# A change to a kernel

A Trainium2 kernel in Tile for eight cores. Each change is traced through the code before it is run; then its result is given, and at the end why.

## The inputs

From the reference program:

~~~python
D_MODEL = 2048
BATCH = 1
SEQ = 256
DEPTH = 1
ATTN_WIDTH = D_MODEL // 2
RWKV_WIDTH = D_MODEL - ATTN_WIDTH
ATTN_HEAD_DIM = 64
ATTN_HEADS = ATTN_WIDTH // (2 * ATTN_HEAD_DIM)
RWKV_HEAD_SIZE = 64
RWKV_HEADS = RWKV_WIDTH // RWKV_HEAD_SIZE
DECAY_LORA = 64
ICLR_LORA = 64
GATE_LORA = 160
D_FF = 5632
Q_BLOCK = 128
LN_EPS = 1e-5
ATTN_NORM_EPS = 1e-5
GN_EPS = 64e-5
ATTN_COLS = 3 * ATTN_WIDTH
RWKV_COLS = 3 * RWKV_WIDTH + DECAY_LORA + ICLR_LORA + GATE_LORA
IN_COLS = ATTN_COLS + RWKV_COLS
kernel_name = "hymba_diffattn_rwkv7_macaron_deepnorm"
~~~

The reference program's inputs, by name, type and shape, before any split over the cores:

~~~text
x: bfloat16 [1, 256, 2048]
ffn1_w_gate: bfloat16 [1, 2048, 5632]
ffn1_w_up: bfloat16 [1, 2048, 5632]
ffn1_w_down: bfloat16 [1, 5632, 2048]
ln1_g: bfloat16 [1, 2048]
ln1_b: bfloat16 [1, 2048]
w_in: bfloat16 [1, 2048, 6432]
lambda_q1: bfloat16 [1, 64]
lambda_k1: bfloat16 [1, 64]
lambda_q2: bfloat16 [1, 64]
lambda_k2: bfloat16 [1, 64]
attn_norm_g: bfloat16 [1, 128]
rwkv_mu: bfloat16 [1, 3360]
rwkv_w0: bfloat16 [1, 1024]
rwkv_w2: bfloat16 [1, 64, 1024]
rwkv_a0: bfloat16 [1, 1024]
rwkv_a2: bfloat16 [1, 64, 1024]
rwkv_g2: bfloat16 [1, 160, 1024]
rwkv_k_k: bfloat16 [1, 1024]
rwkv_k_a: bfloat16 [1, 1024]
rwkv_r_k: bfloat16 [1, 16, 64]
rwkv_gn_g: bfloat16 [1, 1024]
rwkv_gn_b: bfloat16 [1, 1024]
w_out: bfloat16 [1, 2048, 2048]
ln2_g: bfloat16 [1, 2048]
ln2_b: bfloat16 [1, 2048]
ffn2_w_gate: bfloat16 [1, 2048, 5632]
ffn2_w_up: bfloat16 [1, 2048, 5632]
ffn2_w_down: bfloat16 [1, 5632, 2048]
ln3_g: bfloat16 [1, 2048]
ln3_b: bfloat16 [1, 2048]
~~~

## The kernel

This version passes the check below. Parts that the changes do not touch are left out, as marked.

~~~python
import numpy as np
import ml_dtypes
import concourse.bass as bass
from concourse import mybir
DEBUG = None
GROUPS = [list(range(8))]
BF = mybir.dt.bfloat16
F32 = mybir.dt.float32
ACTF = mybir.ActivationFunctionType
ALU = mybir.AluOpType
AX = mybir.AxisListType
ALPHA = 2.0 ** 0.25
LN_EPS = 1e-5
GN_EPS = 64e-5
ATTN_EPS = 1e-5
LAMBDA_INIT = 0.2
ALL = ("core_a", "core_b", "hbm")
def input_shard_spec():
    spec = {}
    for n in ("ffn1", "ffn2"):
        spec[n + "_w_gate"] = (None, None, ALL)
        spec[n + "_w_up"] = (None, None, ALL)
        spec[n + "_w_down"] = (None, ALL, None)
    for n in ("w0", "a0", "k_k", "k_a", "gn_g", "gn_b", "r_k"):
        spec["rwkv_" + n] = (None, ALL) if n != "r_k" else (None, ALL, None)
    for n in ("w2", "a2", "g2"):
        spec["rwkv_" + n] = (None, None, ALL)
    return spec
# ... lines 29 to 40 left out
    names, off, cols = {}, 0, []
# ... lines 42 to 46 left out
def _bias_table():
    t = np.zeros((8, 128, 384), np.float64)
    q = np.arange(128)
    k = np.arange(256)
    for h in range(8):
        slope = 2.0 ** (-(h + 1))
        for half, (lo, n) in enumerate(((0, 128), (128, 256))):
            dist = (q[:, None] + 128 * half) - k[None, :n]
            t[h, :, lo:lo + n] = np.where(dist >= 0, -8.0 * slope * dist, -1e30)
    return t.astype(ml_dtypes.bfloat16)
def kernel(tc, ins, outs):
    nc = tc.nc
    V, S, P, T, SY = nc.vector, nc.scalar, nc.gpsimd, nc.tensor, nc.sync
    pid = nc.sync.partition_id()
    out = outs[0]
    def nosync(later, earlier):
        tc.add_manual_dep(later.ins, earlier.ins.name,
                          mybir.DependencyInfo(mybir.DependencyClass.NoSync, mybir.DependencyReason.DATA),
                          reason="order in bank")
# ... lines 66 to 71 left out
    with ExitStack() as es:
        cp = es.enter_context(tc.sbuf_pool(name="const", bufs=1))
# ... lines 74 to 76 left out
        def psum(shape, dt=F32, tag="sm"):
            return pp.tile(shape, dt, name="ps_" + tag, tag=tag, bufs=2 if tag == "sm" else 3)
        HT = ("ffa", "ffb")
        xtok = [ap.tile([128, 2048], BF, name="y", tag="y", bufs=2) for _ in range(2)]
        idt = cp.tile([128, 128], BF, name="idt")
        nc.scalar.dma_start(out=idt[:], in_=cdram[:, 0:128])
        cst = cp.tile([128, carr.shape[1]], BF, name="cst")
        C = {k: cst[:, o:o + n] for k, (o, n) in names.items()}
        C["ident"] = idt[:]
        inflight = []
        def ld(dst, src, depth=3):
            d = SY.dma_start(out=dst, in_=src)
            if len(inflight) >= depth:
                tc.add_manual_dep(d.ins, inflight[-depth].ins.name,
                                  mybir.DependencyInfo(mybir.DependencyClass.Sync, mybir.DependencyReason.DATA),
                                  reason="few loads in flight")
            inflight.append(d)
        lq = cp.tile([128, 4, 64], BF, name="lq")
        for j, nm in enumerate(("lambda_q1", "lambda_k1", "lambda_q2", "lambda_k2")):
            nc.gpsimd.dma_start(out=lq[:, j, :], in_=ins[nm][0].partition_broadcast(128))
        def load_x(q):
            for h in range(2):
                SY.dma_start(out=xtok[h][:, q * 512:(q + 1) * 512],
                             in_=ins["x"][0, 128 * h:128 * h + 128, q * 512:(q + 1) * 512])
        def load_gu(n, hook=None):
            gu = []
            for kk in range(8):
                if hook and kk % 2 == 0:
                    hook(kk // 2)
                t = wp.tile([128, 2, 1408], BF, name="wgu", tag="wgu", bufs=8)
# ... lines 107 to 117 left out
        def load_dn(n):
            ld_ = ld if n == "ffn2" else (lambda o, i_: SY.dma_start(out=o, in_=i_))
            wd = [wp.tile([128, 2048], BF, name="wdn", tag="wdn", bufs=6) for _ in range(6)]
            for f in range(2):
                fs = slice(1024 * f, 1024 * f + 1024)
                for j in range(6):
                    if j > 0:
                        ld_(wd[j][:, fs], ins[n + "_w_down"][0, j * 128 - 64:j * 128 + 64, fs])
                    else:
                        ld_(wd[j][64:128, fs], ins[n + "_w_down"][0, 0:64, fs])
            return wd
        gu1 = load_gu("ffn1", load_x)
        lngb = []
        for n in (1,):
            t = cp.tile([128, 2, 256], BF, name=f"ln{n}")
            for j, s in enumerate("gb"):
                nc.gpsimd.dma_start(
                    out=t[:, j, :],
                    in_=ins[f"ln{n}_{s}"][0].rearrange("(c f) -> c f", c=8).unsqueeze(1).to_broadcast([8, 16, 256]))
            lngb.append(t)
        xown = cp.tile([128, 2, 256], BF, name="xown")
        for h in range(2):
            SY.dma_start(out=xown[:, h, :],
                         in_=ins["x"][0, bass.ds(pid * 16 + 128 * h, 16), :].rearrange("t (c f) -> c t f", c=8))
        prow = cp.tile([16, 128], BF, name="prow")
        V.memset(prow[:], 0.0)
        cols = {}
        def prows(names_, src, eng=nc.gpsimd):
            j = len(cols)
            for n_, nm in enumerate(names_):
                cols[nm] = j + n_
            eng.dma_start(out=prow[j:j + len(names_), 0:src.shape[-1]], in_=src)
        mu = ins["rwkv_mu"]
        prows(["mu_r", "mu_k", "mu_v"],
              mu[0, 0:3072].rearrange("(a f) -> a f", a=3)[:, bass.ds(pid * 128, 128)], SY)
        prows(["mu_wa", "mu_g0"], mu[0, 3072:3328].rearrange("(a f) -> a f", a=2))
        prows(["mu_g1"], mu[:, 3328:3360])
        prows(["w0"], ins["rwkv_w0"][:, :])
        prows(["a0"], ins["rwkv_a0"][:, :])
        prows(["k_k"], ins["rwkv_k_k"][:, :])
        prows(["k_a"], ins["rwkv_k_a"][:, :])
        prows(["r_k"], ins["rwkv_r_k"][:].rearrange("o h k -> o (h k)"))
        wd1 = load_dn("ffn1")
        biast = cp.tile([128, 384], BF, name="biast")
# ... lines 162 to 165 left out
        def load_cols(lst):
            for nm, base in lst:
                t = wp.tile([128, 16, 128], BF, name="w_" + nm)
                for e in range(4):
                    ld(t[:, 4 * e:4 * e + 4, :],
                       win[512 * e:512 * e + 512, bass.ds(pid * 128 + base, 128)].rearrange("(k p) f -> p k f", p=128))
                wcol[nm] = t
        load_cols((("k", 4096), ("r", 3072), ("v", 5120)))
        wl = wp.tile([128, 16, 288], BF, name="wl")
        for e in range(4):
            ld(wl[:, 4 * e:4 * e + 4, :], win[512 * e:512 * e + 512, 6144:6432].rearrange("(k p) f -> p k f", p=128))
        lora2 = cp.tile([128, 128], BF, name="lora2")
        SY.dma_start(out=lora2[0:64, :], in_=ins["rwkv_w2"][0])
        SY.dma_start(out=lora2[64:128, :], in_=ins["rwkv_a2"][0])
        g2a = cp.tile([128, 128], BF, name="g2a")
        g2b = cp.tile([32, 128], BF, name="g2b")
        SY.dma_start(out=g2a[:], in_=ins["rwkv_g2"][0, 0:128, :])
        SY.dma_start(out=g2b[:], in_=ins["rwkv_g2"][0, 128:160, :])
        gnb = cp.tile([128, 2, 128], BF, name="gnb")
        SY.dma_start(out=gnb[:, 0, :], in_=ins["rwkv_gn_g"][0].partition_broadcast(128))
        SY.dma_start(out=gnb[:, 1, :], in_=ins["rwkv_gn_b"][0].partition_broadcast(128))
        ang = cp.tile([128, 128], BF, name="ang")
        SY.dma_start(out=ang[:], in_=ins["attn_norm_g"][0].partition_broadcast(128))
        for n in (2, 3):
            t = cp.tile([128, 2, 256], BF, name=f"ln{n}")
            for j, s in enumerate("gb"):
                SY.dma_start(
                    out=t[:, j, :],
                    in_=ins[f"ln{n}_{s}"][0].rearrange("(c f) -> c f", c=8).unsqueeze(1).to_broadcast([8, 16, 256]))
            lngb.append(t)
        load_cols((("aq", 0), ("ak", 1024), ("av", 2048)))
        wo = []
        for j in range(2):
            t = wp.tile([128, 2048], BF, name=f"wo{j}")
            for e in range(2):
                ld(t[:, 1024 * e:1024 * e + 1024], ins["w_out"][0, bass.ds(pid * 128 + 1024 * j, 128), 1024 * e:1024 * e + 1024])
            wo.append(t)
        avg = cp.tile([128, 128], F32, name="avg")
        nc.scalar.dma_start(out=avg[:], in_=adram[:])
        gu2 = load_gu("ffn2")
        wd2 = load_dn("ffn2")
        xT = [ap.tile([128, 16, 128], BF, name="xT", tag="xall", bufs=2) for _ in range(2)]
        xe = [None, None]
        for q in range(4):
            for h in range(2):
                ps = psum([128, 4, 128], BF, "sm")
                for k in range(4):
                    T.transpose(ps[:, k, :], xtok[h][:, (q * 4 + k) * 128:(q * 4 + k + 1) * 128], C["ident"])
                xe[h] = (V.tensor_copy if h else S.copy)(xT[h][:, q * 4:(q + 1) * 4, :], ps[:])
        with tc.issue_after(xe[0].ins), tc.issue_after(xe[1].ins):
            lt = cp.tile([128, 2, 64], F32, name="lt")
            V.tensor_tensor(lt[:, 0, :], lq[:, 0, :], lq[:, 1, :], ALU.mult)
            V.tensor_tensor(lt[:, 1, :], lq[:, 2, :], lq[:, 3, :], ALU.mult)
            ls = cp.tile([128, 2], F32, name="ls")
            V.tensor_reduce(ls[:], lt[:], axis=AX.X, op=ALU.add)
            le = cp.tile([128, 2], F32, name="le")
            S.activation(le[:], ls[:], ACTF.Exp)
            nlam = cp.tile([128, 1], F32, name="nlam")
# ... lines 224 to 227 left out
        def evac(o, i_):
            evac_flip[0] ^= 1
            if evac_flip[0]:
                V_last[0] = V.tensor_copy(o, i_)
            else:
                S_last[0] = S.copy(o, i_)
# ... lines 234 to 257 left out
        def evac2(e, o, i_):
            if e:
                V.tensor_copy(o, i_)
            else:
                S.copy(o, i_)
        def new_acc(h):
            return [psum([128, 4, 128], F32, HT[h]) for _ in range(3)]
        def swiglu_h(acc):
            sil = ap.tile([128, 6, 128], F32, name="sil", tag="sil", bufs=1)
            hT = ap.tile([128, 6, 128], BF, name="hT", tag="hT", bufs=2)
            S.activation(sil[64:128, 0:4, :], acc[0][0:64, :, :], ACTF.Silu)
            S.activation(sil[0:64, 1:5, :], acc[0][64:128, :, :], ACTF.Silu)
            S.activation(sil[64:128, 4:6, :], acc[1][0:64, 0:2, :], ACTF.Silu)
            S.activation(sil[0:64, 5, :], acc[1][64:128, 0, :], ACTF.Silu)
            V.tensor_tensor(hT[64:128, 0, :], sil[64:128, 0, :], acc[1][64:128, 1, :], ALU.mult)
            V.tensor_tensor(hT[:, 1:3, :], sil[:, 1:3, :], acc[1][:, 2:4, :], ALU.mult)
            V.tensor_tensor(hT[:, 3:6, :], sil[:, 3:6, :], acc[2][:, 0:3, :], ALU.mult)
            return hT
        def down(hT, wd, hooks={}):
            y = ap.tile([128, 2048], BF, name="y", tag="y", bufs=2)
            for fc in range(4):
                ps = psum([128, 512], F32, "sm")
                after = hooks[fc]() if fc in hooks else None
                for j in range(6):
                    sl = slice(0, 128) if j > 0 else slice(64, 128)
                    m = T.matmul(ps[:], hT[sl, j, :], wd[j][sl, fc * 512:(fc + 1) * 512], start=(j == 0), stop=(j == 5))
                    if j == 0 and after is not None:
                        nosync(m, after)
                evac(y[:, fc * 512:(fc + 1) * 512], ps[:])
            return y
        def a2a(y, h):
            r = ap.tile([128, 8, 256], BF, name="rcv", tag="rcv", bufs=2)
            with tc.collective(replica_groups=GROUPS, shared_outs=[r[:]], sems=1, stream=f"half{h}") as cc:
                inc = cc.remote_dma_broadcast_einops(r[:], y[:], remote_sem=cc.sems[0],
                                                     rearrange="R (S t) (c f) -> S (c t) R f", sizes=dict(c=8, t=16))
                cc.wait_inc(cc.sems[0], inc, acquire=[r[:]])
            return r
        def ag(src, h, last=False):
            r = ap.tile([128, 8, 256], BF, name="xall", tag="xall", bufs=2)
            with tc.collective(replica_groups=GROUPS, shared_outs=[r[:]], sems=1, stream=f"half{h}") as cc:
                if last:
                    inc = cc.remote_dma_broadcast_einops(r[:], src[:], remote_sem=cc.sems[0],
                                                         repeat="R (c t) f -> S (R t) c f", sizes=dict(c=8, t=16))
                else:
                    inc = cc.remote_dma_broadcast_einops(r[:], src[:], remote_sem=cc.sems[0], repeat="R p f -> S p R f")
                cc.wait_inc(cc.sems[0], inc, acquire=[r[:]])
            return r
        def ln(r, res, coef, gb, tg, last=False):
            hh_ = HT.index(tg)
            box = {}
            def stage1():
                ps = psum([128, 256], F32, tg)
                T.matmul(ps[:], resw[coef][:], res[:], start=True, stop=False)
                for s in range(8):
                    m = T.matmul(ps[:], C["ident"], r[:, s, :], start=False, stop=(s == 7))
                st = ap.tile([128, 8], F32, name="st", tag="st", bufs=2)
                s2 = ap.tile([128, 1], F32, name="st2", tag="st2", bufs=2)
                junk = ap.tile([128, 256], BF, name="junk", tag="junk", bufs=1)
                V.tensor_reduce(st[:, 0:1], ps[:], axis=AX.X, op=ALU.add)
                S.activation(junk[:], ps[:], ACTF.Square, accum_out=s2[:])
                box.update(ps=ps, st=st, s2=s2)
                return m
            def stage2():
                st, ps = box["st"], box["ps"]
                ps2 = psum([128, 4], F32, tg)
                T.matmul(ps2[:, 0:3], avg[:], epst[coef][:], start=True, stop=False)
                T.matmul(ps2[:, 0:1], avg[:], st[:, 0:1], start=False, stop=False)
                T.matmul(ps2[:, 2:3], navg[:], st[:, 0:1], start=False, stop=False)
                m = T.matmul(ps2[:, 1:2], avg[:], box["s2"][:], start=False, stop=True)
                V.tensor_copy(st[:, 2:5], ps2[:, 0:3])
                V.scalar_tensor_tensor(st[:, 5:6], st[:, 2:3], st[:, 4:5], st[:, 3:4], ALU.mult, ALU.add)
                P.tensor_tensor(st[:, 6:7], st[:, 5:6], mhalf[:, 0:1], ALU.pow)
                z = ap.tile([128, 256], F32, name="z", tag="z", bufs=2)
                V.scalar_tensor_tensor(z[:], ps[:], st[:, 2:3], gb[:, 0, :], ALU.subtract, ALU.mult)
                xb = ap.tile([128, 256], BF, name="xb", tag="xb", bufs=2)
                V.scalar_tensor_tensor(xb[:], z[:], st[:, 6:7], gb[:, 1, :], ALU.mult, ALU.add)
                box.update(z=z, xb=xb)
                return m
            def stage3():
                st, z, xb = box["st"], box["z"], box["xb"]
                if last:
                    return ag(xb, hh_, True), None
                pst = psum([128, 2, 128], BF, tg)
                for j in range(2):
                    T.transpose(pst[:, j, :], xb[:, j * 128:(j + 1) * 128], C["ident"])
                xt = ap.tile([128, 256], BF, name="xt", tag="xt", bufs=2)
                S_last[0] = S.copy(xt[:], pst[:].rearrange("p a b -> p (a b)"))
                xa = ag(xt, hh_)
                rs = ap.tile([128, 256], F32, name="resid", tag="resid", bufs=4)
                V_last[0] = V.scalar_tensor_tensor(rs[:], z[:], st[:, 6:7], gb[:, 1, :], ALU.mult, ALU.add)
                return xa, rs
            return stage1, stage2, stage3
        def ln_all(*a, **k):
            s1, s2, s3 = ln(*a, **k)
            s1()
            s2()
            return s3()
        def xall_ap(xa, k):
            c, j = divmod(k, 2)
            return xa[:, :, j * 128 + c * 16:j * 128 + c * 16 + 16]
        mhalf = cp.tile([128, 2], F32, name="mhalf")
        resw, epst = {}, {}
        ident32 = cp.tile([128, 128], F32, name="ident32")
        navg = cp.tile([128, 128], F32, name="navg")
        resid = []
        with tc.issue_after(xe[0].ins), tc.issue_after(xe[1].ins):
            V.memset(mhalf[:], -0.5)
            V.tensor_copy(ident32[:], C["ident"])
            for cf_ in (0.5, 1.0):
                w = cp.tile([128, 128], F32, name=f"resw{cf_}")
                V.tensor_scalar(w[:], ident32[:], ALPHA / cf_, None, ALU.mult)
                resw[cf_] = w
                e = cp.tile([128, 3], F32, name=f"epst{cf_}")
# ... lines 371 to 373 left out
        acc = {0: new_acc(0), 1: new_acc(1)}
        rhs1 = lambda k, h: xT[h][:, k, :]
        for k in range(12):
            for h in range(2):
                gateup(rhs1, gu1, h, acc, (k,))
        gateup(rhs1, gu1, 0, acc, range(12, 16), True)
        gateup(rhs1, gu1, 1, acc, range(12, 14))
        mid1 = lambda: gateup(rhs1, gu1, 1, acc, range(14, 16), True)
        rA = a2a(down(swiglu_h(acc[0]), wd1, {2: mid1}), 0)
        with tc.issue_after(V_last[0].ins), tc.issue_after(S_last[0].ins):
            V.tensor_scalar(navg[:], avg[:], -1.0, None, ALU.mult)
            for h in range(2):
                t = ap.tile([128, 256], F32, name="resid", tag="resid", bufs=4)
                S.copy(t[:], xown[:, h, :])
                resid.append(t)
        hB = swiglu_h(acc[1])
        l1, l2, l3 = ln(rA, resid[0], 0.5, lngb[0], HT[0])
        yB = down(hB, wd1, {2: l1, 3: l2})
        xa0, res0 = l3()
        rB = a2a(yB, 1)
        last_evac = [V_last[0], S_last[0]]
        hold = ExitStack()
# ... lines 396 to 399 left out
        prm = cp.tile([128, 16], F32, name="prm")
        V.tensor_copy(prm[:], pst_[:])
        pc = lambda nm, n=128: prm[0:n, cols[nm]:cols[nm] + 1]
        drv = cp.tile([128, 4], F32, name="drv")
        V.tensor_scalar(drv[:, 0:1], pc("w0"), 0.5, None, ALU.mult)
        V.tensor_scalar(drv[:, 1:2], pc("a0"), 0.5, None, ALU.mult)
        V.tensor_scalar(drv[:, 2:3], pc("k_a"), 0.5, None, ALU.mult)
        V.tensor_scalar(drv[:, 3:4], pc("k_a"), -0.5, 1.0, ALU.mult, ALU.add)
        w0h, a0h, kah, omka = (drv[:, j:j + 1] for j in range(4))
        ang8 = cp.tile([128, 128], F32, name="ang8")
        V.tensor_scalar(ang8[:], ang[:], 1.0 - LAMBDA_INIT, None, ALU.mult)
        hold.close()
        lraw = ap.tile([128, 3, 257], F32, name="lraw")
        raw = ap.tile([128, 3, 257], F32, name="raw")
        V.memset(lraw[:, :, 0:1], 0.0)
        V.memset(raw[:, :, 0:1], 0.0)
        qk = ap.tile([128, 2, 256], BF, name="qk")
        vat = ap.tile([128, 2, 128], BF, name="vat")
        KBZs = [ap.tile([128, 2, 2, 128], BF, name=f"KBZ{h}") for h in range(2)]
        for t in KBZs:
            P.memset(t[:], 0.0)
        Z0 = ap.tile([128, 128], BF, name="zst", tag="zst", bufs=3)
        V.memset(Z0[:], 0.0)
        state = [Z0]
        hook_dep = [None]
        def mm16(xa, o, w_of):
            for k in range(16):
                m = T.matmul(o.rearrange("p (r t) -> p r t", t=16), w_of(k), xall_ap(xa, k), start=(k == 0), stop=(k == 15))
                if k == 0 and hook_dep[0] is not None:
                    nosync(m, hook_dep[0])
                    hook_dep[0] = None
        def proj_rw(h, xa, hooks=()):
            tsl = slice(1 + 128 * h, 129 + 128 * h)
            b0 = psum([128, 3, 128], F32, HT[h])
            b1 = psum([128, 3, 128], F32, HT[h])
            hooks = list(hooks)
            for j, nm in enumerate("krv"):
                if hooks and j != 1:
                    hook_dep[0] = hooks.pop(0)()
                mm16(xa, b1[:, j, :], lambda k: wcol[nm][:, k, :])
            S.copy(raw[:, :, tsl], b1[:])
            for j, (lo, n) in enumerate(((0, 128), (128, 128), (256, 32))):
                mm16(xa, b0[0:n, j, :], lambda k: wl[:, k, lo:lo + n])
            V.tensor_copy(lraw[:, 0:2, tsl], b0[:, 0:2, :])
            V.tensor_copy(lraw[0:32, 2, tsl], b0[0:32, 2, :])
        def proj_at(h, xa):
            b2 = psum([128, 3, 128], F32)
            mm16(xa, b2[:, 0, :], lambda k: wcol["aq"][:, k, :])
            mm16(xa, b2[:, 1, :], lambda k: wcol["ak"][:, k, :])
            mm16(xa, b2[:, 2, :], lambda k: wcol["av"][:, k, :])
            S.copy(qk[:, :, 128 * h:128 * h + 128], b2[:, 0:2, :])
            vT = ap.tile([128, 128], BF, name="vT", tag="vT", bufs=1)
            V.tensor_copy(vT[:], b2[:, 2, :])
            pv = psum([128, 128], BF)
            T.transpose(pv[:], vT[:], C["ident"])
            S.copy(vat[:, h, :], pv[:])
        def attn(h):
            nk = 128 * (h + 1)
            boff = 0 if h == 0 else 128
            es_ = ap.tile([128, 2, 256], F32, name="es", tag="es", bufs=1)
            sm = ap.tile([128, 8], F32, name="asm", tag="asm", bufs=2)
            for m in range(2):
                ps = psum([128, 256], F32)
                sl = slice(64 * m, 64 * m + 64)
                T.matmul(ps[:, 0:nk], qk[sl, 0, 128 * h:128 * h + 128], qk[sl, 1, 0:nk], start=True, stop=False)
                T.matmul(ps[:, 0:nk], C["ident"], biast[:, boff:boff + nk], start=False, stop=True)
                V.tensor_reduce(sm[:, m:m + 1], ps[:, 0:nk], axis=AX.X, op=ALU.max)
                V.tensor_scalar(sm[:, 2 + m:3 + m], sm[:, m:m + 1], -0.125, None, ALU.mult)
                S.activation(es_[:, m, 0:nk], ps[:, 0:nk], ACTF.Exp, bias=sm[:, 2 + m:3 + m], scale=0.125,
                             accum_out=sm[:, 4 + m:5 + m])
            V.reciprocal(sm[:, 6:8], sm[:, 4:6])
            V.tensor_tensor(sm[:, 7:8], sm[:, 7:8], nlam[:], ALU.mult)
            pb = ap.tile([128, 256], BF, name="pb", tag="pb", bufs=1)
            V.tensor_scalar(es_[:, 1, 0:nk], es_[:, 1, 0:nk], sm[:, 7:8], None, ALU.mult)
            V.scalar_tensor_tensor(pb[:, 0:nk], es_[:, 0, 0:nk], sm[:, 6:7], es_[:, 1, 0:nk], ALU.mult, ALU.add)
            pst = psum([128, 2, 128], BF)
            pT = ap.tile([128, 2, 128], BF, name="pT", tag="pT", bufs=1)
            for j in range(h + 1):
                T.transpose(pst[:, j, :], pb[:, j * 128:(j + 1) * 128], C["ident"])
            S.copy(pT[:, 0:h + 1, :], pst[:, 0:h + 1, :])
            po = psum([128, 128], F32)
            for j in range(h + 1):
                T.matmul(po[:], pT[:, j, :], vat[:, j, :], start=(j == 0), stop=(j == h))
            sq = ap.tile([128, 128], F32, name="asq", tag="asq", bufs=1)
            sn = ap.tile([128, 4], F32, name="asn", tag="asn", bufs=2)
            V.tensor_scalar(sq[:], po[:], 2.0 ** 70, -(2.0 ** 70), ALU.min, ALU.max)
            S.activation(sq[:], sq[:], ACTF.Square, scale=2.0 ** -32, accum_out=sn[:, 0:1])
            V.tensor_scalar(sn[:, 1:2], sn[:, 0:1], 1.0 / 128, ATTN_EPS * 2.0 ** -64, ALU.mult, ALU.add)
            V.tensor_scalar(sn[:, 3:4], sn[:, 0:1], 2.0 ** 64, 2.0 ** -32, ALU.is_lt, ALU.mult)
            P.tensor_tensor(sn[:, 2:3], sn[:, 1:2], mhalf[:, 0:1], ALU.pow)
            V.tensor_tensor(sn[:, 2:3], sn[:, 2:3], sn[:, 3:4], ALU.mult)
            ob = ap.tile([128, 128], BF, name="aob", tag="aob", bufs=1)
            V.scalar_tensor_tensor(ob[:], po[:], sn[:, 2:3], ang8[:], ALU.mult, ALU.mult)
            pst2 = psum([128, 128], BF)
            T.transpose(pst2[:], ob[:], C["ident"])
            oT = ap.tile([128, 128], BF, name="oT", tag="oTa", bufs=2)
            S.copy(oT[:], pst2[:])
            return oT, ob
        psum_ = psum
        bc2 = lambda nm: C[nm].unsqueeze(1).to_broadcast([128, 2, C[nm].shape[1]])
        def rwkv(h):
            tmp = lambda shape, dt, nm, bufs=2: ap.tile(shape, dt, name=nm, tag="rw_" + nm, bufs=bufs)
            psum = lambda shape, dt: psum_(shape, dt, HT[h])
            KBZ = KBZs[h]
            cur = slice(1 + 128 * h, 129 + 128 * h)
            prv = slice(128 * h, 128 + 128 * h)
            ld = tmp([128, 3, 128], F32, "ld", 1)
            V.tensor_tensor(ld[:, 0:2, :], lraw[:, 0:2, prv], lraw[:, 0:2, cur], ALU.subtract)
            V.tensor_tensor(ld[0:32, 2, :], lraw[0:32, 2, prv], lraw[0:32, 2, cur], ALU.subtract)
            lsb = tmp([128, 128], BF, "lsb")
            lsg = tmp([128, 2, 128], F32, "lsg", 1)
            ls0 = tmp([128, 128], F32, "ls0", 1)
            V.scalar_tensor_tensor(ls0[:], ld[:, 0, :], pc("mu_wa"), lraw[:, 0, cur], ALU.mult, ALU.add)
            V.scalar_tensor_tensor(lsg[:, 0, :], ld[:, 1, :], pc("mu_g0"), lraw[:, 1, cur], ALU.mult, ALU.add)
            V.scalar_tensor_tensor(lsg[0:32, 1, :], ld[0:32, 2, :], pc("mu_g1", 32), lraw[0:32, 2, cur], ALU.mult, ALU.add)
            S.activation(lsb[0:64, :], ls0[0:64, :], ACTF.Tanh)
            V.tensor_copy(lsb[64:128, :], ls0[64:128, :])
            sg = tmp([128, 2, 128], BF, "sg")
            S.activation(lsg[:, 0, :], lsg[:, 0, :], ACTF.Tanh, scale=0.5)
            S.activation(lsg[0:32, 1, :], lsg[0:32, 1, :], ACTF.Tanh, scale=0.5)
            V.tensor_scalar(sg[:, 0, :], lsg[:, 0, :], 0.5, 0.5, ALU.mult, ALU.add)
            V.tensor_scalar(sg[0:32, 1, :], lsg[0:32, 1, :], 0.5, 0.5, ALU.mult, ALU.add)
            d = tmp([128, 3, 128], F32, "d", 1)
            V.tensor_tensor(d[:], raw[:, :, prv], raw[:, :, cur], ALU.subtract)
            krv = tmp([128, 3, 128], F32, "krv", 1)
            for j, nm in enumerate(("mu_k", "mu_r", "mu_v")):
                V.scalar_tensor_tensor(krv[:, j, :], d[:, j, :], pc(nm), raw[:, j, cur], ALU.mult, ALU.add)
            kf, rf, vf = (krv[:, j, :] for j in range(3))
            vb = tmp([128, 128], BF, "vb")
            S.copy(vb[:], vf)
            pw = psum([128, 128], F32)
            T.matmul(pw[:], lora2[0:64, :], lsb[0:64, :], start=True, stop=True)
            pa = psum([128, 128], F32)
            T.matmul(pa[:], lora2[64:128, :], lsb[64:128, :], start=True, stop=True)
            thw = tmp([128, 128], F32, "thw", 1)
            S.activation(thw[:], pw[:], ACTF.Tanh, bias=w0h, scale=0.5)
            tha = tmp([128, 128], F32, "tha")
            S.activation(tha[:], pa[:], ACTF.Tanh, bias=a0h, scale=0.5)
            lw = tmp([128, 128], F32, "lw", 1)
            cf = -0.5 * float(np.exp(-0.5))
            V.tensor_scalar(lw[:], thw[:], cf, cf, ALU.mult, ALU.add)
            cum = tmp([128, 128], F32, "cum", 1)
            V.tensor_tensor_scan(cum[:], C["reset"], lw[:], 0.0, ALU.mult, ALU.add)
            Pt = tmp([128, 2, 65], F32, "Pt")
            V.memset(Pt[:, :, 0:1], 1.0)
            S.activation(Pt[:, :, 1:65], cum[:].rearrange("p (c t) -> p c t", c=2), ACTF.Exp)
            iP = tmp([128, 128], F32, "iP")
            S.activation(iP[:], cum[:], ACTF.Exp, scale=-1.0)
            kk = tmp([128, 128], F32, "kk")
            V.tensor_scalar(kk[:], kf, pc("k_k"), None, ALU.mult)
            kk2 = tmp([128, 128], BF, "kk2", 1)
            S.activation(kk2[:], kk[:], ACTF.Square)
            pn = psum([128, 2], F32)
            T.matmul(pn[:], kk2[:], C["blkind"], start=True, stop=True)
            rt = tmp([128, 4], F32, "rt")
            V.tensor_scalar(rt[:, 0:2], pn[:], 1e-24, None, ALU.max)
# ... lines 556 to 558 left out
            rn = psum([128, 128], F32)
            T.matmul(rn[:], rtb[:].rearrange("p h k -> p (h k)"), ident32[:], start=True, stop=True)
            V.tensor_tensor(kk[:], kk[:], rn[:], ALU.mult)
            km = tmp([128, 128], F32, "km")
            V.tensor_scalar(km[:], tha[:], kah, omka, ALU.mult, ALU.add)
            V.tensor_tensor(km[:], km[:], kf, ALU.mult)
            bt = tmp([128, 128], F32, "bt")
            V.tensor_scalar(bt[:], tha[:], 0.5, 0.5, ALU.mult, ALU.add)
            V.tensor_tensor(bt[:], bt[:], kk[:], ALU.mult)
            AR = tmp([128, 2, 128], BF, "AR")
            c2 = lambda a: a.rearrange("p (c t) -> p c t", c=2)
            V.tensor_tensor(c2(AR[:, 0, :]), c2(kk[:]), Pt[:, :, 0:64], ALU.mult)
            V.tensor_tensor(c2(AR[:, 1, :]), c2(rf), Pt[:, :, 1:65], ALU.mult)
            Kt = tmp([128, 128], BF, "Kt")
            V.tensor_tensor(Kt[:], km[:], iP[:], ALU.mult)
            Bt = tmp([128, 128], BF, "Bt")
            V.tensor_tensor(Bt[:], bt[:], iP[:], ALU.mult)
            rk = tmp([128, 128], BF, "rk")
            V.scalar_tensor_tensor(rk[:], rf, pc("r_k"), km[:], ALU.mult, ALU.mult)
            KM = tmp([128, 2, 2, 128], BF, "KM")
            BX = tmp([128, 2, 3, 128], BF, "BX")
            BM = BX
            hs = lambda hh: slice(64 * hh, 64 * hh + 64)
            arv = lambda hh: AR[hs(hh), :, :].rearrange("p a t -> p (a t)")
            for hh in range(2):
                psb = psum([128, 384], F32)
                T.matmul(psb[:, 0:256], Bt[hs(hh), :], arv(hh), start=True, stop=True)
                T.matmul(psb[:, 256:384], AR[hs(hh), 0, :], Bt[hs(hh), :], start=True, stop=True)
                V.tensor_tensor(BX[:, hh, :, :].rearrange("p a t -> p (a t)"), psb[:], C["maskbx"], ALU.mult)
            for hh in range(2):
                psk = psum([128, 256], F32)
                T.matmul(psk[:], Kt[hs(hh), :], arv(hh), start=True, stop=True)
                V.tensor_tensor(KM[:, hh, :, :].rearrange("p a t -> p (a t)"), psk[:], C["maskk"], ALU.mult)
            V_ = tmp([128, 128], BF, "Vt")
            W = tmp([128, 2, 2, 64], BF, "W", 3)
            pst = psum([128, 4, 128], BF)
            for j, a in enumerate((Kt[:], Bt[:], vb[:], AR[:, 0, :])):
                T.transpose(pst[:, j, :], a, C["ident"])
            S.copy(V_[:], pst[:, 2, :])
            S.copy(W[:, :, 0, :], pst[:, 3, :].rearrange("p (h k) -> p h k", h=2))
            for c in range(2):
                rs_ = slice(64 * c, 64 * c + 64)
                S.copy(KBZ[rs_, c, :, :], pst[rs_, 0:2, :])
            pl = psum([128, 2, 64], F32)
            for hh in range(2):
                T.matmul(pl[:, hh, :], KM[:, hh, 0, :], V_[:, hs(hh)], start=True, stop=True)
            S.copy(W[:, :, 1, :], pl[:])
            X = [BX[:, hh, 2, :] for hh in range(2)]
            XT = [BM[:, hh, 0, :] for hh in range(2)]
            U0 = tmp([128, 128], BF, "U0")
            WA = tmp([128, 128], BF, "WA")
            for st_ in range(6):
                last = st_ == 5
                pq = None
                if not last:
                    pq = psum([128, 2, 2, 128], F32)
                    sq = tmp([128, 2, 2, 128], BF, "sq")
                    nX, nXT = [], []
                    for hh in range(2):
                        if st_ < 4:
                            T.matmul(pq[:, hh, 0, :], XT[hh], X[hh], start=True, stop=True)
                        T.matmul(pq[:, hh, 1, :], X[hh], XT[hh], start=True, stop=True)
                        o = slice(0 if st_ < 4 else 1, 2)
                        evac2(hh, sq[:, hh, o, :], pq[:, hh, o, :])
                        nX.append(sq[:, hh, 0, :])
                        nXT.append(sq[:, hh, 1, :])
                pw_ = psum([128, 2, 2, 64], F32)
                for hh in range(2):
# ... lines 627 to 630 left out
                if last:
                    S.copy(WA[:].rearrange("p (h k) -> p h k", h=2), pw_[:, :, 0, :])
                    V.tensor_scalar(U0[:].rearrange("p (h k) -> p h k", h=2), pw_[:, :, 1, :], -1.0, None, ALU.mult)
                else:
                    Wn = tmp([128, 2, 2, 64], BF, "W", 3)
                    evac2(st_ % 2, Wn[:], pw_[:])
                    W = Wn
                    X, XT = nX, nXT
            QT = tmp([128, 128], BF, "QT")
            psq = psum([128, 128], F32)
            for hh in range(2):
                T.matmul(psq[hs(hh), :], WA[:, hs(hh)], BM[:, hh, 1, :], start=True, stop=True)
            V.tensor_tensor(QT[:], AR[:, 1, :], psq[:], ALU.subtract)
            GT = tmp([128, 2, 128], BF, "GT")
            psg = psum([128, 2, 128], F32)
            for c in range(2):
                T.matmul(psg[:, c, :], WA[:], KBZ[:, c, 1, :], start=True, stop=True)
            V.tensor_tensor(GT[:], bc2("ident"), psg[:], ALU.subtract)
            zs = [state[0]]
            for c in range(2):
                psz = psum([128, 128], F32)
                T.matmul(psz[:], KBZ[:, c, 0, :], V_[:], start=True, stop=False)
                T.matmul(psz[:], KBZ[:, c, 1, :], U0[:], start=False, stop=False)
                T.matmul(psz[:], GT[:, c, :], zs[c][:], start=False, stop=True)
                zn = ap.tile([128, 128], BF, name="zst", tag="zst", bufs=3)
                V.scalar_tensor_tensor(zn[:], psz[:], Pt[:, c, 64:65], C["blkones"], ALU.mult, ALU.mult)
                zs.append(zn)
            state[0] = zs[2]
            yst = tmp([128, 2, 16], F32, "yst")
            yn = tmp([128, 128], F32, "yn", 1)
            py = psum([128, 128], F32)
            m0 = None
            for hh in range(2):
                m = T.matmul(py[:, hs(hh)], KM[:, hh, 1, :], V_[:, hs(hh)], start=(hh == 0), stop=False, skip_group_check=True)
                if hh:
                    nosync(m, m0)
                else:
                    m0 = m
                m = T.matmul(py[:, hs(hh)], BM[:, hh, 1, :], U0[:, hs(hh)], start=False, stop=False, skip_group_check=True)
                nosync(m, m0)
            for c in range(2):
                cs = slice(64 * c, 64 * c + 64)
                T.matmul(py[cs, :], QT[:, cs], zs[c][:], start=False, stop=True, skip_group_check=True)
            for hh in range(2):
                V.bn_stats(yst[:, hh, 0:6], py[:, hs(hh)])
                V.bn_aggr(yst[:, hh, 6:8], yst[:, hh, 0:6])
            V.tensor_scalar(yst[:, :, 8:9], yst[:, :, 7:8], GN_EPS, None, ALU.add)
            P.tensor_tensor(yst[:, :, 9:10], yst[:, :, 8:9], mhalf[:].unsqueeze(2), ALU.pow)
            for hh in range(2):
                V.tensor_scalar(yn[:, hs(hh)], py[:, hs(hh)], yst[:, hh, 6:7], yst[:, hh, 9:10], ALU.subtract, ALU.mult)
            V.tensor_tensor(yn[:], yn[:], gnb[:, 0, :], ALU.mult)
            V.tensor_tensor(yn[:], yn[:], gnb[:, 1, :], ALU.add)
            pbn = psum([128, 2], F32)
            T.matmul(pbn[:], rk[:], C["blkind"], start=True, stop=True)
            bon = tmp([128, 2], F32, "bon", 1)
            V.tensor_copy(bon[:], pbn[:])
            for hh in range(2):
                V.scalar_tensor_tensor(yn[:, hs(hh)], V_[:, hs(hh)], bon[:, hh:hh + 1], yn[:, hs(hh)], ALU.mult, ALU.add)
            pg = psum([128, 128], F32)
            T.matmul(pg[:], sg[:, 0, :], g2a[:], start=True, stop=False)
            T.matmul(pg[:], sg[0:32, 1, :], g2b[:], start=False, stop=True)
            ob = tmp([128, 128], BF, "ob", 1)
            V.tensor_tensor(ob[:], yn[:], pg[:], ALU.mult)
            pst2 = psum([128, 128], BF)
            T.transpose(pst2[:], ob[:], C["ident"])
            oT = ap.tile([128, 128], BF, name="oTr", tag="oTr", bufs=2)
            S.copy(oT[:], pst2[:])
            return oT, ob
        def wout(oa, orw):
            y = ap.tile([128, 2048], BF, name="y", tag="y", bufs=2)
            for fc in range(4):
                ps = psum([128, 512], F32, "sm")
                T.matmul(ps[:], oa[:], wo[0][:, fc * 512:(fc + 1) * 512], start=True, stop=False)
                T.matmul(ps[:], orw[:], wo[1][:, fc * 512:(fc + 1) * 512], start=False, stop=True)
                evac(y[:, fc * 512:(fc + 1) * 512], ps[:])
            return y
        dbg = DEBUG
        obs = [None, None]
        x2 = []
        def dump(h, oba, obr):
            if dbg in ("attn", "rwkv"):
                o = oba if dbg == "attn" else obr
                nc.sync.dma_start(out=out[0, 128 * h:128 * h + 128, 0:128], in_=o[:])
        m1, m2, m3 = ln(rB, resid[1], 0.5, lngb[0], HT[1])
        proj_rw(0, xa0)
        m1()
        m2()
        xa1, res1 = m3()
        xas = [xa0, xa1]
        oTr0, obr0 = rwkv(0)
        proj_at(0, xa0)
        oTa0, oba0 = attn(0)
        proj_rw(1, xa1)
        proj_at(1, xa1)
        x2.append(ln_all(a2a(wout(oTa0, oTr0), 0), res0, 1.0, lngb[1], HT[0]))
        oTr1, obr1 = rwkv(1)
        oTa1, oba1 = attn(1)
        x2.append(ln_all(a2a(wout(oTa1, oTr1), 1), res1, 1.0, lngb[1], HT[1]))
        dump(0, oba0, obr0)
        dump(1, oba1, obr1)
        rhs2 = lambda k, h: xall_ap(x2[h][0], k)
        fin = []
        acc2 = {h: new_acc(h) for h in range(2)}
        gateup(rhs2, gu2, 0, acc2, range(12))
        gateup(rhs2, gu2, 0, acc2, range(12, 16), True)
        gateup(rhs2, gu2, 1, acc2, range(14))
        mid2 = lambda: gateup(rhs2, gu2, 1, acc2, range(14, 16), True)
        rA = a2a(down(swiglu_h(acc2[0]), wd2, {2: mid2}), 0)
        fin.append(ln_all(rA, x2[0][1], 0.5, lngb[2], HT[0], last=True)[0])
        rB = a2a(down(swiglu_h(acc2[1]), wd2), 1)
        fin.append(ln_all(rB, x2[1][1], 0.5, lngb[2], HT[1], last=True)[0])
        if dbg in ("x1", "x2"):
            src = xas if dbg == "x1" else [x2[0][0], x2[1][0]]
            for h in range(2):
                nc.sync.dma_start(out=out[0, 128 * h:128 * h + 128, :], in_=src[h][:].rearrange("p r f -> p (r f)"))
        if dbg is None:
            for h in range(2):
                for e, eng in enumerate((nc.sync, nc.scalar)):
                    es_ = slice(64 * e, 64 * e + 64)
                    eng.dma_start(out=out[0, 128 * h + 64 * e:128 * h + 64 * e + 64, :],
                                  in_=fin[h][es_, :, :].rearrange("p c f -> p (c f)"))
~~~

## The check

Each version is built for the chip and then run in the instruction-level simulator with its race detector on. The run must end, and the outputs must be finite and agree with the reference within bounds. A version can fail by a data race, a semaphore race, a deadlock, NaN or inf, wrong values, a read of memory that it has not written, or a refusal by the build. The simulator fills memory that was never written with NaN and refuses most reads of bytes that still belong to an earlier tile. Tile gives a tile its slot at its first write; tiles of one tag take their slots in the order in which the code first writes them, while other ready work may be reordered; a deadlock over slots is found when the kernel is built.

## Change 1, to the kernel above

~~~diff
--- before.py
+++ after.py
@@ -170,10 +170,10 @@
                     ld(t[:, 4 * e:4 * e + 4, :],
                        win[512 * e:512 * e + 512, bass.ds(pid * 128 + base, 128)].rearrange("(k p) f -> p k f", p=128))
                 wcol[nm] = t
-        load_cols((("k", 4096), ("r", 3072), ("v", 5120)))
         wl = wp.tile([128, 16, 288], BF, name="wl")
         for e in range(4):
             ld(wl[:, 4 * e:4 * e + 4, :], win[512 * e:512 * e + 512, 6144:6432].rearrange("(k p) f -> p k f", p=128))
+        load_cols((("k", 4096), ("r", 3072), ("v", 5120)))
         lora2 = cp.tile([128, 128], BF, name="lora2")
         SY.dma_start(out=lora2[0:64, :], in_=ins["rwkv_w2"][0])
         SY.dma_start(out=lora2[64:128, :], in_=ins["rwkv_a2"][0])
@@ -401,6 +401,9 @@
         V.tensor_copy(prm[:], pst_[:])
         pc = lambda nm, n=128: prm[0:n, cols[nm]:cols[nm] + 1]
         drv = cp.tile([128, 4], F32, name="drv")
+        omu = cp.tile([128, 16], F32, name="omu")
+        V.tensor_scalar(omu[:], prm[:], -1.0, 1.0, ALU.mult, ALU.add)
+        om = lambda nm, n=128: omu[0:n, cols[nm]:cols[nm] + 1]
         V.tensor_scalar(drv[:, 0:1], pc("w0"), 0.5, None, ALU.mult)
         V.tensor_scalar(drv[:, 1:2], pc("a0"), 0.5, None, ALU.mult)
         V.tensor_scalar(drv[:, 2:3], pc("k_a"), 0.5, None, ALU.mult)
@@ -408,6 +411,10 @@
         w0h, a0h, kah, omka = (drv[:, j:j + 1] for j in range(4))
         ang8 = cp.tile([128, 128], F32, name="ang8")
         V.tensor_scalar(ang8[:], ang[:], 1.0 - LAMBDA_INIT, None, ALU.mult)
+        half = cp.tile([128, 1], F32, name="half")
+        V.memset(half[:], 0.5)
+        warm = cp.tile([128, 1], F32, name="warm")
+        S.activation(warm[:], drv[:, 0:1], ACTF.Exp, scale=0.0)
         hold.close()
         lraw = ap.tile([128, 3, 257], F32, name="lraw")
         raw = ap.tile([128, 3, 257], F32, name="raw")
@@ -433,17 +440,26 @@
             b0 = psum([128, 3, 128], F32, HT[h])
             b1 = psum([128, 3, 128], F32, HT[h])
             hooks = list(hooks)
+            def hook():
+                if hooks:
+                    hook_dep[0] = hooks.pop(0)()
+            for j, (lo, n) in enumerate(((0, 128), (128, 128), (256, 32))):
+                mm16(xa, b0[0:n, j, :], lambda k: wl[:, k, lo:lo + n])
+            lt1 = ap.tile([128, 3, 128], F32, name="lt1", tag="lt1", bufs=1)
+            V.tensor_copy(lraw[:, 0:2, tsl], b0[:, 0:2, :])
+            V.tensor_copy(lraw[0:32, 2, tsl], b0[0:32, 2, :])
+            for j, (nm, n) in enumerate((("mu_wa", 128), ("mu_g0", 128), ("mu_g1", 32))):
+                S.activation(lt1[0:n, j, :], b0[0:n, j, :], ACTF.Identity, scale=om(nm, n))
+            kt1 = ap.tile([128, 3, 128], F32, name="kt1", tag="kt1", bufs=1)
             for j, nm in enumerate("krv"):
-                if hooks and j != 1:
-                    hook_dep[0] = hooks.pop(0)()
+                hook()
                 mm16(xa, b1[:, j, :], lambda k: wcol[nm][:, k, :])
             S.copy(raw[:, :, tsl], b1[:])
-            for j, (lo, n) in enumerate(((0, 128), (128, 128), (256, 32))):
-                mm16(xa, b0[0:n, j, :], lambda k: wl[:, k, lo:lo + n])
-            V.tensor_copy(lraw[:, 0:2, tsl], b0[:, 0:2, :])
-            V.tensor_copy(lraw[0:32, 2, tsl], b0[0:32, 2, :])
+            for j, nm in enumerate(("mu_k", "mu_r", "mu_v")):
+                S.activation(kt1[:, j, :], b1[:, j, :], ACTF.Identity, scale=om(nm))
+            return lt1, kt1
         def proj_at(h, xa):
-            b2 = psum([128, 3, 128], F32)
+            b2 = psum([128, 3, 128], F32, "sm" if h == 0 else HT[1])
             mm16(xa, b2[:, 0, :], lambda k: wcol["aq"][:, k, :])
             mm16(xa, b2[:, 1, :], lambda k: wcol["ak"][:, k, :])
             mm16(xa, b2[:, 2, :], lambda k: wcol["av"][:, k, :])
@@ -497,43 +513,32 @@
             return oT, ob
         psum_ = psum
         bc2 = lambda nm: C[nm].unsqueeze(1).to_broadcast([128, 2, C[nm].shape[1]])
-        def rwkv(h):
+        def rwkv(h, lt1, kt1):
             tmp = lambda shape, dt, nm, bufs=2: ap.tile(shape, dt, name=nm, tag="rw_" + nm, bufs=bufs)
             psum = lambda shape, dt: psum_(shape, dt, HT[h])
             KBZ = KBZs[h]
             cur = slice(1 + 128 * h, 129 + 128 * h)
             prv = slice(128 * h, 128 + 128 * h)
-            ld = tmp([128, 3, 128], F32, "ld", 1)
-            V.tensor_tensor(ld[:, 0:2, :], lraw[:, 0:2, prv], lraw[:, 0:2, cur], ALU.subtract)
-            V.tensor_tensor(ld[0:32, 2, :], lraw[0:32, 2, prv], lraw[0:32, 2, cur], ALU.subtract)
             lsb = tmp([128, 128], BF, "lsb")
             lsg = tmp([128, 2, 128], F32, "lsg", 1)
             ls0 = tmp([128, 128], F32, "ls0", 1)
-            V.scalar_tensor_tensor(ls0[:], ld[:, 0, :], pc("mu_wa"), lraw[:, 0, cur], ALU.mult, ALU.add)
-            V.scalar_tensor_tensor(lsg[:, 0, :], ld[:, 1, :], pc("mu_g0"), lraw[:, 1, cur], ALU.mult, ALU.add)
-            V.scalar_tensor_tensor(lsg[0:32, 1, :], ld[0:32, 2, :], pc("mu_g1", 32), lraw[0:32, 2, cur], ALU.mult, ALU.add)
+            V.scalar_tensor_tensor(ls0[:], lraw[:, 0, prv], pc("mu_wa"), lt1[:, 0, :], ALU.mult, ALU.add)
             S.activation(lsb[0:64, :], ls0[0:64, :], ACTF.Tanh)
-            V.tensor_copy(lsb[64:128, :], ls0[64:128, :])
-            sg = tmp([128, 2, 128], BF, "sg")
-            S.activation(lsg[:, 0, :], lsg[:, 0, :], ACTF.Tanh, scale=0.5)
-            S.activation(lsg[0:32, 1, :], lsg[0:32, 1, :], ACTF.Tanh, scale=0.5)
-            V.tensor_scalar(sg[:, 0, :], lsg[:, 0, :], 0.5, 0.5, ALU.mult, ALU.add)
-            V.tensor_scalar(sg[0:32, 1, :], lsg[0:32, 1, :], 0.5, 0.5, ALU.mult, ALU.add)
-            d = tmp([128, 3, 128], F32, "d", 1)
-            V.tensor_tensor(d[:], raw[:, :, prv], raw[:, :, cur], ALU.subtract)
+            S.copy(lsb[64:128, :], ls0[64:128, :])
             krv = tmp([128, 3, 128], F32, "krv", 1)
             for j, nm in enumerate(("mu_k", "mu_r", "mu_v")):
-                V.scalar_tensor_tensor(krv[:, j, :], d[:, j, :], pc(nm), raw[:, j, cur], ALU.mult, ALU.add)
+                V.scalar_tensor_tensor(krv[:, j, :], raw[:, j, prv], pc(nm), kt1[:, j, :], ALU.mult, ALU.add)
             kf, rf, vf = (krv[:, j, :] for j in range(3))
             vb = tmp([128, 128], BF, "vb")
-            S.copy(vb[:], vf)
             pw = psum([128, 128], F32)
             T.matmul(pw[:], lora2[0:64, :], lsb[0:64, :], start=True, stop=True)
             pa = psum([128, 128], F32)
             T.matmul(pa[:], lora2[64:128, :], lsb[64:128, :], start=True, stop=True)
             thw = tmp([128, 128], F32, "thw", 1)
             S.activation(thw[:], pw[:], ACTF.Tanh, bias=w0h, scale=0.5)
-            tha = tmp([128, 128], F32, "tha")
+            kk2 = tmp([128, 128], BF, "kk2", 1)
+            S.activation(kk2[:], kf, ACTF.Square, scale=pc("k_k"))
+            tha = tmp([128, 128], F32, "tha", 1)
             S.activation(tha[:], pa[:], ACTF.Tanh, bias=a0h, scale=0.5)
             lw = tmp([128, 128], F32, "lw", 1)
             cf = -0.5 * float(np.exp(-0.5))
@@ -543,12 +548,10 @@
             Pt = tmp([128, 2, 65], F32, "Pt")
             V.memset(Pt[:, :, 0:1], 1.0)
             S.activation(Pt[:, :, 1:65], cum[:].rearrange("p (c t) -> p c t", c=2), ACTF.Exp)
-            iP = tmp([128, 128], F32, "iP")
+            iP = tmp([128, 128], F32, "iP", 1)
             S.activation(iP[:], cum[:], ACTF.Exp, scale=-1.0)
-            kk = tmp([128, 128], F32, "kk")
+            kk = tmp([128, 128], F32, "kk", 1)
             V.tensor_scalar(kk[:], kf, pc("k_k"), None, ALU.mult)
-            kk2 = tmp([128, 128], BF, "kk2", 1)
-            S.activation(kk2[:], kk[:], ACTF.Square)
             pn = psum([128, 2], F32)
             T.matmul(pn[:], kk2[:], C["blkind"], start=True, stop=True)
             rt = tmp([128, 4], F32, "rt")
@@ -559,12 +562,13 @@
             rn = psum([128, 128], F32)
             T.matmul(rn[:], rtb[:].rearrange("p h k -> p (h k)"), ident32[:], start=True, stop=True)
             V.tensor_tensor(kk[:], kk[:], rn[:], ALU.mult)
-            km = tmp([128, 128], F32, "km")
-            V.tensor_scalar(km[:], tha[:], kah, omka, ALU.mult, ALU.add)
+            km = tmp([128, 128], F32, "km", 1)
+            S.activation(km[:], tha[:], ACTF.Identity, scale=kah, bias=omka)
             V.tensor_tensor(km[:], km[:], kf, ALU.mult)
-            bt = tmp([128, 128], F32, "bt")
-            V.tensor_scalar(bt[:], tha[:], 0.5, 0.5, ALU.mult, ALU.add)
+            bt = tmp([128, 128], F32, "bt", 1)
+            S.activation(bt[:], tha[:], ACTF.Identity, scale=0.5, bias=half[:])
             V.tensor_tensor(bt[:], bt[:], kk[:], ALU.mult)
+            S.copy(vb[:], vf)
             AR = tmp([128, 2, 128], BF, "AR")
             c2 = lambda a: a.rearrange("p (c t) -> p c t", c=2)
             V.tensor_tensor(c2(AR[:, 0, :]), c2(kk[:]), Pt[:, :, 0:64], ALU.mult)
@@ -596,9 +600,6 @@
                 T.transpose(pst[:, j, :], a, C["ident"])
             S.copy(V_[:], pst[:, 2, :])
             S.copy(W[:, :, 0, :], pst[:, 3, :].rearrange("p (h k) -> p h k", h=2))
-            for c in range(2):
-                rs_ = slice(64 * c, 64 * c + 64)
-                S.copy(KBZ[rs_, c, :, :], pst[rs_, 0:2, :])
             pl = psum([128, 2, 64], F32)
             for hh in range(2):
                 T.matmul(pl[:, hh, :], KM[:, hh, 0, :], V_[:, hs(hh)], start=True, stop=True)
@@ -609,6 +610,23 @@
             WA = tmp([128, 128], BF, "WA")
             for st_ in range(6):
                 last = st_ == 5
+                if st_ == 2:
+                    for c in range(2):
+                        rs_ = slice(64 * c, 64 * c + 64)
+                        S.copy(KBZ[rs_, c, :, :], pst[rs_, 0:2, :])
+                if st_ == 1:
+                    sg = tmp([128, 2, 128], BF, "sg")
+                    for j, (nm, n) in enumerate((("mu_g0", 128), ("mu_g1", 32))):
+                        V.scalar_tensor_tensor(lsg[0:n, j, :], lraw[0:n, j + 1, prv], pc(nm, n), lt1[0:n, j + 1, :], ALU.mult, ALU.add)
+                        S.activation(lsg[0:n, j, :], lsg[0:n, j, :], ACTF.Tanh, scale=0.5)
+                        S.activation(sg[0:n, j, :], lsg[0:n, j, :], ACTF.Identity, scale=0.5, bias=half[0:n, :])
+                    pbn = psum([128, 2], F32)
+                    T.matmul(pbn[:], rk[:], C["blkind"], start=True, stop=True)
+                    bon = tmp([128, 2], F32, "bon", 1)
+                    V.tensor_copy(bon[:], pbn[:])
+                    gbon = tmp([128, 128], F32, "gbon", 1)
+                    for hh in range(2):
+                        V.scalar_tensor_tensor(gbon[:, hs(hh)], V_[:, hs(hh)], bon[:, hh:hh + 1], gnb[:, 1, hs(hh)], ALU.mult, ALU.add)
                 pq = None
                 if not last:
                     pq = psum([128, 2, 2, 128], F32)
@@ -677,15 +695,9 @@
             V.tensor_scalar(yst[:, :, 8:9], yst[:, :, 7:8], GN_EPS, None, ALU.add)
             P.tensor_tensor(yst[:, :, 9:10], yst[:, :, 8:9], mhalf[:].unsqueeze(2), ALU.pow)
             for hh in range(2):
-                V.tensor_scalar(yn[:, hs(hh)], py[:, hs(hh)], yst[:, hh, 6:7], yst[:, hh, 9:10], ALU.subtract, ALU.mult)
-            V.tensor_tensor(yn[:], yn[:], gnb[:, 0, :], ALU.mult)
-            V.tensor_tensor(yn[:], yn[:], gnb[:, 1, :], ALU.add)
-            pbn = psum([128, 2], F32)
-            T.matmul(pbn[:], rk[:], C["blkind"], start=True, stop=True)
-            bon = tmp([128, 2], F32, "bon", 1)
-            V.tensor_copy(bon[:], pbn[:])
+                V.scalar_tensor_tensor(yn[:, hs(hh)], py[:, hs(hh)], yst[:, hh, 6:7], gnb[:, 0, hs(hh)], ALU.subtract, ALU.mult)
             for hh in range(2):
-                V.scalar_tensor_tensor(yn[:, hs(hh)], V_[:, hs(hh)], bon[:, hh:hh + 1], yn[:, hs(hh)], ALU.mult, ALU.add)
+                V.scalar_tensor_tensor(yn[:, hs(hh)], yn[:, hs(hh)], yst[:, hh, 9:10], gbon[:, hs(hh)], ALU.mult, ALU.add)
             pg = psum([128, 128], F32)
             T.matmul(pg[:], sg[:, 0, :], g2a[:], start=True, stop=False)
             T.matmul(pg[:], sg[0:32, 1, :], g2b[:], start=False, stop=True)
@@ -712,18 +724,17 @@
                 o = oba if dbg == "attn" else obr
                 nc.sync.dma_start(out=out[0, 128 * h:128 * h + 128, 0:128], in_=o[:])
         m1, m2, m3 = ln(rB, resid[1], 0.5, lngb[0], HT[1])
-        proj_rw(0, xa0)
-        m1()
+        lk0 = proj_rw(0, xa0, (m1,))
         m2()
         xa1, res1 = m3()
         xas = [xa0, xa1]
-        oTr0, obr0 = rwkv(0)
+        oTr0, obr0 = rwkv(0, *lk0)
         proj_at(0, xa0)
         oTa0, oba0 = attn(0)
-        proj_rw(1, xa1)
+        x2.append(ln_all(a2a(wout(oTa0, oTr0), 0), res0, 1.0, lngb[1], HT[0]))
+        lk1 = proj_rw(1, xa1)
         proj_at(1, xa1)
-        x2.append(ln_all(a2a(wout(oTa0, oTr0), 0), res0, 1.0, lngb[1], HT[0]))
-        oTr1, obr1 = rwkv(1)
+        oTr1, obr1 = rwkv(1, *lk1)
         oTa1, oba1 = attn(1)
         x2.append(ln_all(a2a(wout(oTa1, oTr1), 1), res1, 1.0, lngb[1], HT[1]))
         dump(0, oba0, obr0)
~~~

### Trace

1. The hunks in order.
 - `wl` and its four `ld` calls move ahead of `load_cols` for k, r, v.
 - New `cp` tiles: `omu` [128,16] F32 with its accessor `om`, `half` [128,1] and `warm` [128,1].
 - `proj_rw`: group b0 (wl) runs before b1 (krv). New tiles `lt1` and `kt1` [128,3,128] F32, bufs=1, are filled by ScalarE from PSUM, and `hook()` calls any hook handed in.
 - `proj_at(1)` takes b2 from tag `ffb` instead of `sm`.
 - `rwkv`: `ld` and `d` are gone. The token mix reads `prv` plus `lt1`/`kt1`. `kk2` is computed from `kf`. `tha`, `iP`, `kk`, `km`, `bt` drop to one buffer, and several ops move to ScalarE.
 - The KBZ copies move to `st_ == 2`. `sg`, `pbn`, `bon` and new `gbon` sit at `st_ == 1`.
 - The group norm tail is folded into two ops per head.
 - Call order: `m1` becomes a hook, and x2[0]'s a2a/LN precedes `proj_rw(1)`.

2. Loads. `ld` adds an edge only to `inflight[-depth]`, an earlier DMA. Permuting the list keeps every edge pointing backwards. `wl` and the `w_*` tiles have their own names, and their readers come much later. Nothing can cycle here.

3. `omu`, `om`. Is all of `prm` written? `V.tensor_copy(prm[:], pst_[:])` fills all 16 columns. Rows of `prow` that no `prows` call loads hold zero from `V.memset(prow[:], 0.0)`. `cols` counts 3+2+6 = 11 names, under 16. `omu = -1*prm + 1` is finite. The lines creating `pst_` are left out, but the copy is of the full tile.

4. `warm` reads `drv[:, 0:1]`, written just above by `pc("w0")*0.5`. Scale 0 gives exp(0) = 1, and nobody reads the result. `half` is set to 0.5 on VectorE before ScalarE reads it, a tracked dependency. Both are inside `hold`, whose opening is left out. Its closing directly follows them, and they read only earlier data.

5. The mix algebra. Old: (prev − cur)·mu + cur. New: prev·mu + (1−mu)·cur. These are equal. Index pairing for `kt1`: b1 is filled in order k, r, v and scaled by `mu_k, mu_r, mu_v`; `krv` uses the same order. For `lt1`: j = 0, 1, 2 pair with mu_wa, mu_g0, mu_g1. The late read uses `lraw[0:n, j + 1, prv]` with `lt1[0:n, j + 1, :]` for mu_g0 and mu_g1, which matches. Row range 0:32 for j=2 is what b0 and `lt1` had written.

6. Previous-token columns. h=0: `prv` is 0..127. Column 0 is zeroed, and 1..127 come from `tsl` 1..128. h=1: `prv` is 128..255. Column 128 comes from h=0 and 129..255 from `proj_rw(1)`, which still precedes `rwkv(1)`.

7. PSUM reads of b0 and b1. VectorE copies and ScalarE activations touch one bank. The Trainium skill's PSUM page says two engines there at once collide, even reader with reader. Tile orders same-bank pairs of two engines within a tensor, so these are serialized. Inside b1 each `start=True` clears bits of columns whose group has already ended.

8. Operand legality. ScalarE now takes AP scale and bias: `om(nm, n)` is [n,1], as are `kah`, `omka` and `half[0:n, :]`. The Trainium skill's ScalarE page allows per-partition pointers for both. `kk2 = Square(kf * k_k)` equals the old square of `kk`. `km` and `bt` keep their formulas. No new VectorE op has two PSUM tensors: `py` is paired with `gnb`, and `yn` with `gbon`. Tensor inputs all start at partition 0, so quadrants agree.

9. Hook. `proj_rw(0, xa0, (m1,))`: j=0 pops m1, then j=1, 2 find an empty list. `m1` builds `ps` on `ffb` while b0/b1 are on `ffa`. The returned matmul is ordered before the first k matmul by `nosync`. Can TensorE block for ever there? The LN matmuls need rB, whose sends need yB, which is already computed on each core. No core's send waits for `proj_rw`. `m2` and `m3` follow and read the filled `box`.

10. Is the delayed KBZ copy a slot deadlock? On tag `ffa` (3 banks), `pst` is live until `S.copy(KBZ[rs_, c, :, :], pst[rs_, 0:2, :])`. First writes in between are pl, pq0, pw_0, pbn, pq1, pw_1.
 - With `pst` in slot 0: pl takes 1 and pq0 takes 2. pw_0 needs a free slot. pl's slot frees after `S.copy(W[:, :, 1, :], pl[:])`, which comes earlier and needs only pl.
 - pbn then needs pq0's slot, freed by two `evac2` calls that need nothing from pbn. pq1 and pw_1 then follow on evacuations of pw_0 and pbn.
 - Even if pw_0 had to take slot 0, the KBZ copy needs only the transposes and the early GpSimd memset. It does not depend on pw_0, so it is ready work that may go ahead. Two rotating slots are enough and no cycle forms.

11. Is `pst` rebound before the late copy? The loop binds pq, pw_, pbn, and later `pst2`; `pst` stays the transpose tile. KBZ's readers (`psg`, `psz`) are after the loop. The four lines with pw_'s matmuls are left out and pass unchanged. Loop variables j, nm, n, c, hh are reassigned before each later use.

12. `st_ == 1` block. `sg` is written in rows 0:128 for j=0 and 0:32 for j=1, exactly what the `pg` matmuls read. `lsg` is written before each Tanh. `rk` and `V_` exist by then, and `gnb` is loaded early. Tail: (py−mean)·g, then ·rstd + (V·bon + b), the same as before by distribution.

13. `vb` is now copied after `bt`, still before the transpose that reads it. `krv` is not altered in between.

14. Single buffers. `lt1` of h=1 waits for the `st_ == 1` reader of `rwkv(0)`, and `kt1` for the krv ops. Both belong to the `ffa` chain. `proj_rw(1)` holds only `ffb` banks, which that chain never wants. b2 is the third `ffb` tile after b0 and b1, so it fits.

15. Reordered x2[0]. The `xall` sequence stays xT0, xT1, xa0, xa1, x2[0], x2[1], fin[0], fin[1]. x2[0] needs xa0's slot, whose last reader is `proj_at(0)`, printed earlier. xa1 keeps the other slot through `proj_at(1)`. Collective order per stream is unchanged, the same on every core. `rcv`, `y`, `resid` and `st` see the same sequence of first writes.

16. Space: +1.5 +1.5 +0.5 KiB and small constants, against −3 KiB for `ld` and `d` and −2.5 KiB for the five halved tags. The footprint shrinks. PSUM stays at 2+3+3 banks.

17. Weighing. No fault was found. The riskiest new access is the late read of `pst` at `st_ == 2` while three banks rotate. It is closed by `S.copy(W[:, :, 1, :], pl[:])` and the `evac2` calls, which free the other two banks, and by the copy's independence of pw_0. The forecast is a pass, with left-over risk in the unseen scheduler behaviour.

Verdict before the run: it passes the check (chance of passing: 87 in 100).

### Result

The version passed the check.

## Why change 1 passed

A near version read memory that it had not written, or went out of bounds:

~~~text
concourse.bass_interp.WorkerFailure: Worker process crashed during simulation: 1 (exit code 1), 2 (exit code 1), 3 (exit code 1), 4 (exit code 1), 5 (exit code 1), 6 (exit code 1), 7 (exit code 1), 8 (exit code 1)
Worker 1 raised RuntimeError: Attempt to read data for psum tensor ps_ffa_908 (id: 27) accessed memory that's potentially conflicting with
- ps_ffa_382 (line 78, id: 10)
(The other workers' errors are in this exception's `raised`, and on stderr.)
~~~

From that version to this one:

~~~diff
--- before.py
+++ after.py
@@ -447,5 +447,6 @@
                 mm16(xa, b0[0:n, j, :], lambda k: wl[:, k, lo:lo + n])
             lt1 = ap.tile([128, 3, 128], F32, name="lt1", tag="lt1", bufs=1)
-            V.tensor_copy(lraw[:, :, tsl], b0[:])
+            V.tensor_copy(lraw[:, 0:2, tsl], b0[:, 0:2, :])
+            V.tensor_copy(lraw[0:32, 2, tsl], b0[0:32, 2, :])
             for j, (nm, n) in enumerate((("mu_wa", 128), ("mu_g0", 128), ("mu_g1", 32))):
                 S.activation(lt1[0:n, j, :], b0[0:n, j, :], ACTF.Identity, scale=om(nm, n))
~~~

The change moves the drain of `b0` to the front of `proj_rw`. There it could most easily have broken, because `b0` is only partly written. Its third plane comes from `(256, 32)`: `mm16(xa, b0[0:n, j, :], ...)` with n = 32, so `b0[32:128, 2, :]` is never written. The passing version copies `b0[:, 0:2, :]` whole and then only `b0[0:32, 2, :]`.

The near version read `b0[:]` in one copy. The message names `ps_ffa_908` as read where bytes may still belong to `ps_ffa_382`. That is likely `b0` of `proj_rw(0)`, on tag `ffa`, over an earlier `ffa` tile. The message does not name the instruction, but the only lines that differ are the whole-tile copy and the two sliced copies that replace it.

The deciding rule comes from the stated check and the message: the simulator refuses most reads of bytes that still belong to an earlier tile, and this copy's was refused. The starting kernel held the same two sliced copies at the end of `proj_rw`. The new `lt1` activations keep to `0:n` as well, and later reads of plane 2 of `lraw` and `lt1` stop at row 32. On a chip the near version's extra rows would be stale values that no printed line reads (not run).

The trace in hindsight. Step 5 comes nearest to the deciding place: "Row range 0:32 for j=2 is what b0 and `lt1` had written". It pairs the rows of `b0` with those read, but does not quote the two `lraw` copies that drain `b0`, and step 17 ranks the late `pst` read as riskiest instead. 

The recounts hold: 11 parameter names, 3.5 KiB added against 5.5 KiB removed, 2+3+3 banks. Steps 3, 4 and 11 touch left-out lines: the making of `pst_`, the opening of `hold`, the `pw_` matmuls. The result settles the slot doubt of step 10, the hook doubt of step 9 and the reordered collectives of step 15 for the build and the simulator only.

To carry over. When a moved or rewritten copy drains a PSUM tile that the matmuls fill only in part, compare its rows per plane with the rows written; a whole-tile copy also reads rows that still belong to an earlier tile.
